# A change to a kernel

A Trainium2 kernel in raw Bass. Each change is traced through the code before it is run; then its result is given, and at the end why.

## The inputs

From the reference program:

~~~python
D_MODEL = 1024
BATCH = 1
SEQ = 512
DEPTH = 2
CTX_LEN = 256
GRID_W = 64
HEAD_DIM = 64
N_HEADS_A = 8
N_KV_A = 2
N_HEADS_B = 8
N_KV_B = 2
WINDOW = 128
BLOCK = 128
D_FF = -(-8 * D_MODEL // (3 * 256)) * 256
ROPE_THETA = 10000.0
NORM_EPS = 1e-6
NEG_INF = -1e30
Q_A = N_HEADS_A * HEAD_DIM
KV_A = N_KV_A * HEAD_DIM
Q_B = N_HEADS_B * HEAD_DIM
KV_B = N_KV_B * HEAD_DIM
IN_SIZES = (Q_A, KV_A, KV_A, Q_B, KV_B, KV_B, D_MODEL, D_MODEL)
IN_COLS = Q_A + 2 * KV_A + Q_B + 2 * KV_B + 2 * D_MODEL
ROPE_BASE = 10000.0
RW_HEADS = 4
RW_HEAD_DIM = 64
RW_DIM = RW_HEADS * RW_HEAD_DIM
RW_DECAY_RANK = 32
RW_A_RANK = 32
RW_V_RANK = 32
RW_GATE_RANK = 64
RW_GN_EPS = 64e-5
RW_IN = 3 * RW_DIM + RW_DECAY_RANK + RW_A_RANK + RW_GATE_RANK
RET_HEADS = 4
RET_HEAD_DIM = 64
RET_DIM = RET_HEADS * RET_HEAD_DIM
RET_CHUNK = 128
RET_IN = 4 * RET_DIM
MLA_HEADS = 8
MLA_NOPE = 64
MLA_ROPE = 32
MLA_V = 64
MLA_Q_RANK = 384
MLA_KV_RANK = 256
MLA_DIM = MLA_HEADS * MLA_V
ATTN_BLOCK = 128
def setup_inputs(seed=0):
    out = dict(first_inputs(seed))
    for name, value in second_inputs(seed + 1).items():
        if name != "x":
            out[name + "_2"] = value
    return out
def setup_inputs(seed=0):
    import zlib
    import numpy as np
    out = dict(_drawn_inputs(seed))
    spreads = {}
    factors = {'b_ada': 2.802,
     'norm1_g': 8.0,
     'norm2_g': 4.044,
     'q_norm_g': 8.0,
     'k_norm_g': 8.0,
     'sink_a': 8.0,
     'rw_w2_2': 3.706,
     'rw_a0_2': 3.879,
     'rw_k_k_2': 3.875,
     'rw_gn_w_2': 2.873,
     'rw_gn_b_2': 8.0,
     'rw_v0_2': 200.0,
     'mla_q_norm_2': 7.486,
     'mla_kv_norm_2': 4.463,
     'rw_v1_2': 8.0,
     'rw_v2_2': 8.0}
    for name, (base, spread) in spreads.items():
        noise = np.random.default_rng([zlib.crc32(name.encode()), seed]).standard_normal(out[name].shape)
        drawn = base * np.exp(spread * noise) if base else spread * noise
        out[name] = jnp.asarray(drawn.astype(out[name].dtype))
    for name, factor in factors.items():
        out[name] = (out[name] * factor).astype(out[name].dtype)
    return out
~~~

## The kernel

This version passes the check below. Parts that the changes do not touch are left out, as marked.

~~~python
from contextlib import ExitStack
import numpy as np
import concourse.bass as bass
from concourse import mybir
F32 = mybir.dt.float32
F32R = mybir.dt.float32r
I32 = mybir.dt.int32
ALU = mybir.AluOpType
ACT = mybir.ActivationFunctionType
AX_X = mybir.AxisListType.X
P = 128
D = 1024
KD = D // P
S = 512
C = 256
T = S + C
DEPTH = 2
HD = 64
HEADS = 8
# ... lines 20 to 22 left out
KF = DFF // P
EPS = 1e-6
NEG = -1e30
# ... lines 26 to 28 left out
SPLIT = 2
ADA_COLS = 256
Z_KA, Z_VA, Z_KB, Z_VB, Z_QA, Z_QB, Z_GA, Z_GB = 0, 1, 2, 3, 4, 8, 12, 20
Z_TILES = 28
# ... lines 33 to 37 left out
Q_RANK, KV_RANK, NOPE, ROPE = 384, 256, 64, 32
# ... lines 39 to 56 left out
    at = 0
# ... lines 58 to 108 left out
    parts = {"final1": columns(a["final_norm_g"]), "final2": columns(a["final_norm_2"])}
# ... lines 110 to 135 left out
    before = i[:, None] < i[None, :]
# ... lines 137 to 147 left out
    before, after = np.where(i[None, :] >= i[:, None], 0.0, NEG), np.where(i[None, :] <= i[:, None], 0.0, NEG)
# ... lines 149 to 159 left out
    row, to = (i % CHUNK)[:, None], np.arange(CHUNK)[None, :]
# ... lines 161 to 179 left out
    at, where, rows = 0, {}, []
# ... lines 181 to 186 left out
    def __init__(self, sem):
        self.sem, self.base = sem, 0
    def at(self, n):
        return self.base + n
class Chain:
    def __init__(self, sem):
        self.sem, self.base, self.step, self.loop = sem, 0, 0, None
    def link(self, engine, ins):
        self.step += 1
        ins.then_inc(self.sem, 1)
        value = self.base + self.step
        engine.wait_ge(self.sem, value if self.loop is None else self.loop + value)
    def enter(self, i, per):
        self.base, self.step = self.base + self.step, 0
# ... lines 201 to 203 left out
        self.base, self.step, self.loop = self.base + times * self.per, 0, None
class Gemm:
    def __init__(self, tiles, body, units, parts, segs):
        self.tiles, self.body, self.units, self.parts, self.segs = tiles, body, units, parts, segs
        self.turns = (tiles - 2) // body if (tiles - 2) // body >= 2 else 0
# ... lines 209 to 219 left out
def build(nc, dram, where, where1, where2, where3, n_units):
    with ExitStack() as ctx:
        counts = []
        def count(name):
            counts.append(Count(ctx.enter_context(nc.semaphore(name))))
            return counts[-1]
# ... lines 226 to 228 left out
        def at(name, shape, offset=None, dt=F32):
            if offset is None:
                offset = place["end"]
                place["end"] += -(-4 * int(np.prod(shape[1:])) // 32) * 32
            return nc.alloc_sbuf_tensor_at(name, shape, dt, offset=offset, align_bytes=32), offset
        ring, _ = at("ring", [P, RING, UNIT])
        xL, _ = at("xL", [P, KD, S])
        xC, _ = at("xC", [P, KD, C])
        hL, h_at = at("hL", [P, KD, S])
        hC, _ = at("hC", [P, KD, C])
        low, _ = at("low", [P, KD * T], h_at, F32R)
        high, high_at = at("high", [P, KD * T], None, F32R)
        arena, arena_at = at("arena", [P, Z_TILES * T])
        arena_r, _ = at("arena_r", [P, Z_TILES * T], arena_at, F32R)
        small, _ = at("small", [P, sum(n for _, n in where.values())])
        const, _ = at("const", [P, sum(n for _, n in where1.values())])
        mod, _ = at("mod", [P, 48, 2])
        gain, _ = at("gain", [P, 2, KD, 2])
        eps, _ = at("eps", [P, 2])
        stat, _ = at("stat", [P, 32])
        neg_sink, _ = at("neg_sink", [P, 8])
        keep, _ = at("keep", [P, SHIFTED])
        decay_end, _ = at("decay_end", [P, 2, S // CHUNK])
        tmp, _ = at("tmp", [P, 2, T])
        work, work_at = at("work", [P, 2, T])
        rstd, _ = at("rstd", [P, 2, T])
        vtok, _ = at("vtok", [P, T // P, 2 * P])
        w_high, _ = at("w_high", [P, SPLIT, UNIT], work_at, F32R)
# ... lines 257 to 262 left out
        high_f, _ = at("high_f", [P, KD * T], high_at)
        low_f, _ = at("low_f", [P, KD * T], h_at)
        inv_rms, _ = at("inv_rms", [P, S], cond_at)
        const3, _ = at("const3", [P, sum(n for _, n in where3.values())], cond_at + 4 * S)
        inverses, _ = at("inverses", [P, 4, 2, 4, CHUNK], scan_at)
        related, _ = at("related", [P, 4, 4, CHUNK], scan_at + 8192)
        end_mix, _ = at("end_mix", [P, 4, 4, 2, CHUNK], scan_at + 12288)
        states, _ = at("states", [P, S // CHUNK, 2, CHUNK], scan_at + 20480)
        early, _ = at("early", [P, 4, 4, CHUNK], h_at)
        reads, _ = at("reads", [P, 4, 4, CHUNK], h_at + 4096)
        start_mix, _ = at("start_mix", [P, 4, 4, 2, CHUNK], h_at + 8192)
# ... lines 274 to 278 left out
        high_ready = count("high_ready")
        low_ready = count("low_ready")
# ... lines 281 to 292 left out
        pool_ready = count("pool_ready")
# ... lines 294 to 299 stand in the diff
            at, _ = where[name]
            return small[:, at + n:at + n + w]
        def con(name):
            at, n = where1[name]
# ... lines 304 to 310 stand in the diff
            def load(u, c, i):
                slot = (first + c) % RING
                src = weights[bass.ds(u, 1)].rearrange("a p c -> (a p) c") if i is not None else weights[u]
                if i is not None or u >= RING:
                    sync.wait_ge(unit_free.sem, u - RING + 1)
                sync.dma_start(ring[:, slot, :], src).then_inc(landed[slot].sem, 16)
# ... lines 317 to 328 left out
        def split_unit(act, dve, v, c, i, turns, w_high=w_high, w_low=w_low, SPLIT=SPLIT):
            slot, place = (stream["split"] + c) % SPLIT, (stream["used"] + c) % RING
            if act:
                wait_unit(act, stream["used"] + c, turns, i)
                if i is not None or stream["split"] + c >= SPLIT:
                    act.wait_ge(split_used.sem, v + (stream["split"] + 1 - SPLIT))
                act.activation(w_high[:, slot, :], ring[:, place, :], ACT.Copy).then_inc(unit_high.sem, 1)
            if dve:
# ... lines 337 to 357 stand in the diff
                if u < g.total + g.beyond and not (t == 0 and j in g.done):
                    split_unit(act, dve, u, u, None, 0)
        def gemm_tensor(pe, g, inner=(), late=None):
            assert not g.turns or (g.body * g.units) % RING == 0
            def emit(t, c, i):
# ... lines 363 to 367 left out
                for p, part in enumerate(g.parts):
                    for n, (unit, kt, k) in enumerate(part):
                        v = g.first + c * g.units + unit
# ... lines 371 to 377 stand in the diff
                        products = [(w, x) for w, x in ((hi_w, 1), (hi_w, 2), (lo_w, 1))]
                        for m, (w, x) in enumerate(products):
# ... lines 380 to 391 left out
        def wait_tile(engine, g, t):
            engine.wait_ge(split_used.sem, t * g.units + (stream["split"] + g.first + g.units))
# ... lines 394 to 420 left out
        K8 = [[(0, k, k) for k in range(KD)]]
        def segments(both):
            return [(0, S), (1, C)] if both else [(0, S)]
        CONST2 = Z_TILES * T - sum(n for _, n in where2.values())
        hiL = high[:, 0:KD * S].rearrange("p (k t) -> p k t", t=S)
        hiC = high[:, KD * S:].rearrange("p (k t) -> p k t", t=C)
        loL = low[:, 0:KD * S].rearrange("p (k t) -> p k t", t=S)
        loC = low[:, KD * S:].rearrange("p (k t) -> p k t", t=C)
        def split_h(both, L, Cc):
            return [[(L[:, k, :], hiL[:, k, :], loL[:, k, :])] +
                    ([(Cc[:, k, :], hiC[:, k, :], loC[:, k, :])] if both else []) for k in range(KD)]
# ... lines 432 to 457 left out
        class Modulation:
            gpsimd = sync = None
            BANK_AT = 7 * BANK
            def __init__(self, l, block0, blocks, when, places=()):
                self.l, self.block0, self.blocks, self.when, self.places = l, block0, blocks, when, places
                self.units = 2 * blocks
                assert len(when) == self.units and blocks <= 16
                self.last = when[-1]
                self.hooks = self.last + 4
# ... lines 467 to 500 left out
            def scalar_parts(self, act, t):
                if t == self.last + 1:
                    act.wait_ge(ada_used.sem, ada_used.at(self.units))
                    act.activation(rows[:, :], ps[:, self.BANK_AT:self.BANK_AT + ADA_COLS], ACT.Copy).then_inc(rows_out.sem, 1)
# ... lines 505 to 508 left out
            def finish_columns(self, dve, groups, sets):
# ... lines 510 to 519 left out
                first = 24 * g + KD
# ... lines 521 to 534 left out
        class ModulationBeside(Modulation):
            def __init__(self, l, block0, blocks, when, halves, after=None):
                super().__init__(l, block0, blocks, when)
                self.halves = halves
                self.sets, self.earlier = (1, after.units) if after else (0, 0)
                assert len(halves) <= 5 and self.earlier % len(halves) == 0
            def landed(self, n):
# ... lines 542 to 548 stand in the diff
                    src = dram["ada"][(self.l * 6 * D // ADA_COLS + self.block0) * 2 + n]
                    for m, half in enumerate(self.halves[n % len(self.halves)]):
                        sync.dma_start(half, src[:, m * 512:m * 512 + 512]).then_inc(self.landed(n).sem, 16)
# ... lines 552 to 571 left out
            def scalar_parts(self, act, i):
                if i == self.last + 1:
# ... lines 574 to 576 left out
                    act.activation(rows[:, :], ps[:, self.BANK_AT:self.BANK_AT + ADA_COLS], ACT.Copy).then_inc(rows_out.sem, 1)
                elif i == self.last + 2:
                    act.wait_ge(groups_in.sem, groups_in.at(self.sets + 1))
                    act.activation(rows[:, 0:64], ps[:, self.BANK_AT + ADA_COLS:self.BANK_AT + ADA_COLS + 64],
                                   ACT.Copy).then_inc(groups_out.sem, 1)
# ... lines 582 to 595 left out
            def _(sync):
                sync.dma_start(small[:, :], dram["small"]).then_inc(params_in.sem, 16)
                sync.dma_start(const[:, :], dram["const1"]).then_inc(params_in.sem, 16)
                sync.dma_start(cond[:, :, :], dram["cond"]).then_inc(params_in.sem, 16)
                sync.dma_start(xL[:, :, :], dram["x"]).then_inc(tokens_in.sem, 16)
                sync.dma_start(xC[:, :, :], dram["ctx"]).then_inc(tokens_in.sem, 16)
                first_mod.sync(sync)
                load_units(sync, RING)
                sync.wait_ge(params_in.sem, 48)
            @block.tensor
            def _(pe):
                pe.wait_ge(left_s.sem, 1)
                for t in range(first_mod.hooks):
                    first_mod.tensor_parts(pe, t)
            @block.vector
            def _(dve):
                dve.memset(eps[:, 0:1], EPS).then_inc(left_v.sem, 1)
                dve.memset(eps[:, 1:2], 64e-5).then_inc(left_v.sem, 1)
                dve.wait_ge(params_in.sem, 48)
                dve.tensor_tensor(col("attn0", 0, KD), col("final1", 0, KD), col("attn0", 0, KD), ALU.mult)
                for t in range(first_mod.hooks):
                    first_mod.vector_parts(dve, t)
            @block.scalar
            def _(act):
                act.wait_ge(params_in.sem, 48)
                act.activation(cond[:, :, :], cond[:, :, :], ACT.Silu).then_inc(left_s.sem, 1)
                act.wait_ge(tokens_in.sem, 32)
                for k in range(KD):
                    squares(act, k, [(0, S, xL), (S, C, xC)])
                for t in range(first_mod.hooks):
                    first_mod.scalar_parts(act, t)
            @block.gpsimd
            def _(pool):
                sum_squares(pool, T)
        first_mod.finish()
        left_v.base, left_s.base, params_in.base = 2, 1, 48
# ... lines 632 to 640 left out
                def _(pe):
                    mean_of_squares(pe, [(0, 0, S)])
                @block.scalar
                def _(act):
                    act.wait_ge(pe_ready.sem, pe_ready.at(1))
                    act.activation(rstd[:, 0, 0:S], bank(0), ACT.Abs_reciprocal_sqrt, bias=eps[:, 0:1]).then_inc(act_ready.sem, 1)
                @block.vector
                def _(dve):
                    dve.wait_ge(act_ready.sem, act_ready.at(1))
                    inverse_root(dve, rstd[:, 0, 0:S], bank(0), EPS, rstd[:, 1, 0:S])
                    for k in range(KD):
                        dve.scalar_tensor_tensor(xL[:, k, :], xL[:, k, :], gain_of(k), rstd[:, 0, 0:S], ALU.mult, ALU.mult)
# ... lines 653 to 657 left out
            def __init__(self, both, gain_of, shift_of=None):
                self.both, self.gain_of, self.shift_of = both, gain_of, shift_of
                self.total = T if both else S
                self.mean = ps[:, 6 * BANK:6 * BANK + self.total]
                self.segs = [(0, S, xL, hL)] + ([(S, C, xC, hC)] if both else [])
# ... lines 663 to 727 left out
            def __init__(self, gain_of, halves, twice=None):
                self.gain_of, self.halves, self.twice = gain_of, halves, twice
            def split(self):
                return [[(xL[:, k, :], *self.halves(k))] for k in range(KD)]
            def high(self, act, k, own):
                act.activation(self.halves(k)[0], xL[:, k, :], ACT.Copy, scale=self.gain_of(k)).then_inc(high_ready.sem, 1)
            def low(self, dve, k, own):
                hi, lo = self.halves(k)
                dve.wait_ge(high_ready.sem, high_ready.at(own + k + 1))
                dve.scalar_tensor_tensor(lo, xL[:, k, :], self.gain_of(k), hi.bitcast(F32), ALU.mult,
                                         ALU.subtract).then_inc(low_ready.sem, 1)
# ... lines 739 to 795 left out
        class FirstFinal:
            sync = scalar = None
            def gpsimd(self, pool):
                pool.wait_ge(vec_ready.sem, vec_ready.at(2))
                for k in range(KD):
                    chain_g.link(pool, pool.tensor_scalar(xL[:, k, :], xL[:, k, :], col("final1", k), None, ALU.mult))
                    pool.tensor_tensor(xL[:, k, :], xL[:, k, :], first_root[:, :], ALU.mult)
# ... lines 803 to 813 stand in the diff
                    first += g.tiles * g.units
# ... lines 815 to 822 left out
            def tensor(self, pe):
# ... lines 824 to 826 left out
                for g in self.gemms:
                    gemm_tensor(pe, g, self.inner, late)
                    finish_gemm(g)
# ... lines 830 to 837 stand in the diff
                        if self.normed and self.normed.late and t == 0 and g.first == 0:
# ... lines 839 to 843 left out
                self.evict.vector_end(dve, self.gemms[-1])
# ... lines 845 to 852 stand in the diff
                        if self.normed and self.normed.late and t == 0 and g.first == 0:
# ... lines 854 to 871 left out
            def advance(self):
# ... lines 873 to 878 left out
                if self.evict not in self.inner:
                    self.evict.finish()
                if self.beside:
# ... lines 882 to 889 stand in the diff
                c.base = base
            stream.update(at_start)
            for stage in stages:
# ... lines 893 to 899 left out
                elif name == "scalar":
                    stage.scalar(engine)
                else:
# ... lines 903 to 919 stand in the diff
                    run(sync, "sync", stages, saved)
                @block.tensor
                def _(pe):
                    run(pe, "tensor", stages, saved)
                @block.vector
                def _(dve):
                    run(dve, "vector", stages, saved)
                @block.scalar
                def _(act):
                    run(act, "scalar", stages, saved)
# ... lines 930 to 935 stand in the diff
                pass
# ... lines 937 to 940 left out
            def sums(self, pool, g):
# ... lines 942 to 944 left out
        class ToZ(Evict):
# ... lines 946 to 949 left out
            def scalar(self, act, g, t, c):
                if g.on_scalar:
                    wait_tile(act, g, t)
                    act.activation(z[:, bass.ds(t + g.z0, 1), S:T].rearrange("p a t -> p (a t)"),
                                   bank(4 * (c % 2) + 1, C), ACT.Copy).then_inc(left_s.sem, 1)
        def input_projection(l, normed):
            gemms = []
# ... lines 957 to 965 left out
        class Heads:
# ... lines 967 to 972 left out
            def __init__(self, l):
                self.l, self.both = l, l == 0
                self.square, self.root, self.part = (z[:, Z_GB + 5 + n, :] for n in range(3))
                self.of_norm, self.of_turn = list(self.normed), list(self.turned)
# ... lines 977 to 1068 left out
            def finish(self):
                for c, n in ((values_turned, 2), (values_out, 2), (sq_out, 5), (mean_in, 5), (mean_read, 5), (root_out, 5), (normed_out, 5),
# ... lines 1071 to 1080 stand in the diff
                return e * 1024 + (i % 2 * BANK if pairs[i]["keys"] <= BANK else 0)
            def clear_of(i):
# ... lines 1083 to 1089 left out
            with nc.Block() as block:
                @block.sync
                def _(sync):
                    for part in beside:
                        part.sync_parts(sync)
                @block.tensor
                def _(pe):
                    def scores(i):
                        pair = pairs[i]
                        for e in range(2):
                            if clear_of(i):
                                pe.wait_ge(exp_out.sem, exp_out.at(2 * (clear_of(i) - 1) + e + 1))
                            if pair["wide"] or e:
# ... lines 1103 to 1107 left out
                                if pair["wide"]:
                                    mm.then_inc(scores_in.sem, 1)
                        if not pair["wide"]:
                            mm.then_inc(scores_in.sem, 2)
                    def turn(j):
                        pair = pairs[j]
# ... lines 1114 to 1120 left out
                                mm = pe.transpose(ps[:, to:to + P], probs[:, j % 3, e, m * P:m * P + P], con("ident"))
                            mm.then_inc(turned_in.sem, 1)
# ... lines 1123 to 1130 stand in the diff
                                mm = pe.matmul(ps[e * HD:e * HD + HD, O_AT:O_AT + P], pair["values"][e][m],
                                               probs[:, j % 3, e, m * P:m * P + P], start=(m == 0 and not beside),
                                               stop=(m == tiles - 1), skip_group_check=bool(beside))
                        mm.then_inc(heads_in.sem, 1)
                    for i in range(n + 2):
# ... lines 1136 to 1139 left out
                        for part in beside:
                            if part.busy(i):
                                pe.wait_ge(heads_out.sem, heads_out.at(max(i - 2, 0) + 1))
# ... lines 1143 to 1146 left out
                def _(dve):
                    def maxima(i):
                        pair = pairs[i]
                        st, keys = stat[:, 8 * (i % 4):8 * (i % 4) + 8], pair["keys"]
                        for e in range(2):
                            dve.wait_ge(scores_in.sem, scores_in.at(2 * i + e + 1))
# ... lines 1153 to 1159 left out
                                dve.tensor_scalar(st[:, 2 + e:3 + e], st[:, e:e + 1], -scale, pair["sink"][e][1],
                                                  ALU.mult, ALU.min).then_inc(max_out.sem, 1)
# ... lines 1162 to 1164 left out
                    def normalize(j):
                        pair, st = pairs[j], stat[:, 8 * (j % 4):8 * (j % 4) + 8]
                        dve.wait_ge(exp_out.sem, exp_out.at(2 * j + 2))
                        if pair["sink"] is not None:
                            dve.wait_ge(sinks_out.sem, sinks_out.at(sinks(j + 1)))
# ... lines 1170 to 1182 left out
                def _(act):
                    def copy(j, e):
                        keys = pairs[j]["keys"]
                        act.wait_ge(turned_in.sem, turned_in.at(2 * j + 2))
                        act.activation(probs[:, j % 3, e, 0:keys], ps[:, turned_at(j, e):turned_at(j, e) + keys],
                                       ACT.Copy).then_inc(turned_out.sem, 1)
                    def exponent(i, e):
                        pair, st = pairs[i], stat[:, 8 * (i % 4):8 * (i % 4) + 8]
                        keys = pair["keys"]
                        act.wait_ge(max_out.sem, max_out.at(2 * i + e + 1))
                        if i >= 3:
                            act.wait_ge(heads_in.sem, heads_in.at(i - 2))
# ... lines 1195 to 1197 left out
                    def sink(i):
                        pair, st = pairs[i], stat[:, 8 * (i % 4):8 * (i % 4) + 8]
                        for e in range(2):
                            ins = act.activation(st[:, 6 + e:7 + e], pair["sink"][e][0], ACT.Exp, bias=st[:, 2 + e:3 + e])
                        ins.then_inc(sinks_out.sem, 1)
                    def heads(j):
                        act.wait_ge(heads_in.sem, heads_in.at(j + 1))
                        return act.activation(pairs[j]["y"], ps[:, O_AT:O_AT + P], ACT.Copy)
                    def clear():
                        return act.activation(ps[:, O_AT:O_AT + P], con("ident"), ACT.Copy, scale=0.0)
                    if beside:
                        clear().then_inc(heads_out.sem, 1)
                    for i in range(n + 2):
# ... lines 1211 to 1215 left out
                        if 0 <= i - 1 < n:
                            copy(i - 1, 0)
# ... lines 1218 to 1235 stand in the diff
            halves = (slice(0, HD), slice(HD, 2 * HD))
            ctx_tiles = [S // P, S // P + 1]
            def v_of(branch, e, tiles):
                return [z[:, (Z_VA, Z_VB)[branch], m * P + e * HD:m * P + e * HD + HD] for m in tiles]
            for pair in range(4):
                sink = [(col(f"sink{l}", pair + 4 * e), neg_sink[:, pair + 4 * e:pair + 4 * e + 1]) for e in range(2)]
                for n in range(S // P):
                    near = [m for m in (n - 1, n) if m >= 0]
                    after = [n + 1] if n + 1 < S // P else []
                    w = len(near) * P
                    scores = [[(z[r, Z_QA + pair, n * P:n * P + P], z[r, Z_KA, near[0] * P:near[0] * P + w], 0, w),
                               (z[r, Z_QA + pair, n * P:n * P + P], z[r, Z_KA, S:T], w, C)] +
                              [(z[r, Z_QA + pair, n * P:n * P + P], z[r, Z_KA, m * P:m * P + P], w + C, P) for m in after]
                              for r in halves]
# ... lines 1250 to 1272 stand in the diff
                    gate = z[:, z0 + t, 0:width]
                    ins = act.activation(gate, gate, ACT.Sigmoid)
# ... lines 1275 to 1277 left out
            def high(self, act, g, k):
                act.wait_ge(left_v.sem, left_v.at(k + 1))
                for src, hi, lo in self.halves(k, len(g.segs) == 2):
                    ins = act.activation(hi, src, ACT.Copy)
                ins.then_inc(high_ready.sem, 1)
# ... lines 1283 to 1289 stand in the diff
            def vector(self, dve, g, t, c):
                wait_tile(dve, g, t)
# ... lines 1292 to 1308 left out
        class Residual(Evict):
            def __init__(self, gate, later=None):
                self.gate, self.later = gate, later
# ... lines 1312 to 1318 stand in the diff
            def vector(self, dve, g, t, c):
                wait_tile(dve, g, t)
                for s, w in g.segs:
                    x = (xL, xC)[s][:, t, :]
                    gate = 1.0 if self.gate is None else mod[:, self.gate + t, s:s + 1]
# ... lines 1324 to 1333 stand in the diff
                else:
                    sum_squares(pool, T if len(g.segs) == 2 else S)
        class Swiglu(Evict):
            third_unit = True
            def __init__(self, halves, after, scaled=False):
                self.halves, self.after, self.scaled = halves, after, scaled
                self.third_unit = after < KF
            def high(self, act, k):
                for src, hi, lo in self.halves[k]:
# ... lines 1343 to 1349 stand in the diff
            def scalar(self, act, g, t, c):
# ... lines 1351 to 1400 left out
            def finish(self):
                if self.scaled:
# ... lines 1403 to 1409 stand in the diff
            g.split, g.on_scalar = split, on_scalar
            return g
        def mlp(both, gate, normed, halves, after, beside=None, later=None):
            gates = gemm(KF, 2, 2, [[(0, k, k) for k in range(KD)], [(1, k, k) for k in range(KD)]], segments(both),
                         normed.split() if normed.late else split_h(both, hL, hC), not normed.late)
            down = gemm(KD, 4, 3, [[(k // 8, k % 8, k) for k in range(KF)]], segments(both), halves)
            return [Stage([gates], Swiglu(halves, after, normed.late), normed, beside),
                    Stage([down], Residual(gate, later))]
# ... lines 1418 to 1425 left out
        class Trig:
            def __init__(self):
                self.pos_i, self.pos_f, self.ang, self.turns, self.part, *self.red = (
                    arena[:, KF * S + n * S:KF * S + (n + 1) * S] for n in range(9))
                assert KF * S + 9 * S <= CONST2
            def sync(self, sync):
                sync.wait_ge(split_used.sem, stream["split"])
# ... lines 1433 to 1463 left out
            def finish(self):
                params_in.base += 48
# ... lines 1466 to 1472 stand in the diff
            spans += [hC[:, 4 * n:4 * n + 4, :].rearrange("p k t -> p (k t)") for n in range(2)]
# ... lines 1474 to 1494 stand in the diff
        v_first = hC[:, 0:4, :].rearrange("p (a b) t -> p a (b t)", a=2)
# ... lines 1496 to 1509 left out
        class Prepare(Evict):
            def __init__(self, l):
                self.l = l
                self.low = low_f[:, 0:2 * UNIT].rearrange("p (u x) -> p u x", u=2)
                self.R, self.K, self.V = (z2[:, n:n + 2, :] for n in (Z2_R, Z2_K, Z2_V))
                self.t0, self.t1 = other[:, 0], other[:, 1]
                self.rank_v = first_root[0:RW_V, :]
            def scalar(self, act, g, t, c):
                if t < SHIFTED:
# ... lines 1519 to 1521 left out
                    act.activation(tmp[:, t % 2, 1:S + 1], z2[:, t, :], ACT.Copy,
                                   scale=col(f"mu{self.l}", t)).then_inc(mixed.sem, 1)
# ... lines 1524 to 1533 left out
            def sync_parts(self, sync, t):
                if t == 0:
                    sync.wait_ge(split_used.sem, stream["split"])
                    first = 0 if self.l == 0 else 1
                    for u in range(1 + (self.l > 0)):
                        sync.dma_start(self.low[:, u, :], dram["low_rank"][first + u]).then_inc(low_rank_in.sem, 16)
            def tensor_parts(self, pe, t):
                l, low = self.l, self.low
# ... lines 1542 to 1709 left out
            def __init__(self, l):
                self.l = l
# ... lines 1712 to 1752 left out
        def rwkv_scan(l):
# ... lines 1754 to 1770 left out
            SOLVED, STEPS, CHAIN_AT = (7, 7, 7, 2), (6, 6, 4, 2), 6 * BANK + 384
# ... lines 1772 to 2078 left out
            def __init__(self, tiles, rows, rot, cos, sin, banks):
                self.tiles, self.rows, self.rot, self.cos, self.sin = tiles, rows, rot, cos, sin
                self.banks = [ps[0:rows, b * BANK:b * BANK + S] for b in banks]
# ... lines 2082 to 2110 left out
        def mixers(l):
# ... lines 2112 to 2116 left out
            QR, ROTATE, QN, KN, VN = (1, 2), (3, 4), range(5, 9), range(9, 13), range(13, 17)
# ... lines 2118 to 2131 left out
            K_TOK, V_TOK, SCORES, SUMS, Y, MEAN = 0, 2, (4, 0), 2, 4, 0
# ... lines 2133 to 2145 left out
            with nc.Block() as block:
                @block.sync
                def _(sync):
                    load_units(sync, u0 + 5 + RING)
# ... lines 2150 to 2324 left out
                def _(dve):
# ... lines 2326 to 2381 left out
                    sums = bank(SUMS, 3 * P).rearrange("p (n j d) -> p n j d", n=3, j=2)
# ... lines 2383 to 2406 left out
            for c, n in ((fin_p, 2), (fin_s, 2), (fin_v, 2), (ret_tok, 3), (ret_k, 1), (ret_vout, 1), (ret_s, 2), (ret_p, 2),
# ... lines 2408 to 2413 stand in the diff
                for n in (0, 3, 1, 2):
                    keys = (n + 1) * P
# ... lines 2416 to 2423 stand in the diff
            return arena_r[:, (KF + k) * S:(KF + k + 1) * S], arena_r[:, (KF + KD + k) * S:(KF + KD + k + 1) * S]
        assert (KF + 2 * KD) * S <= CONST2
        def second_projection(l, normed, beside=None):
# ... lines 2427 to 2432 left out
        for l in range(DEPTH):
            rwkv_scan(l)
            mixers(l)
            mla(l)
# ... lines 2437 to 2444 stand in the diff
            project(stages)
        norm(lambda k: col("final2", k))
        with nc.Block() as block:
            @block.sync
            def _(sync):
                sync.dma_start(dram["out"], xL[:, :, :]).then_inc(out_sent.sem, 16)
                sync.wait_ge(out_sent.sem, 16)
# ... lines 2452 to 2458 left out
    parts = constants2()
# ... lines 2460 to 2470 left out
def program(nc, arrays, where, where1, where2, where3):
    dram = {name: nc.dram_tensor(f"in_{name}", v.shape, mybir.dt.from_np(v.dtype), kind="ExternalInput").ap()
            for name, v in arrays.items()}
    dram["out"] = nc.dram_tensor("out_0", [P, KD, S], F32, kind="ExternalOutput").ap()
# ... lines 2475 to 2483 left out
~~~

## The check

Each version is built for the chip and then run in the instruction-level simulator with its race detector on. The run must end, and the outputs must be finite and agree with the reference within bounds. A version can fail by a data race, a semaphore race, a deadlock, NaN or inf, wrong values, a read of memory that it has not written, or a refusal by the build. The simulator fills memory that was never written with NaN and refuses most reads of bytes that still belong to an earlier tile.

## Change 1, to the kernel above

~~~diff
--- before.py
+++ after.py
@@ -294,6 +294,7 @@
         act_second = count("act_second")
         chain_v, chain_s, chain_g = chain("chain_v"), chain("chain_s"), chain("chain_g")
         z = arena[:, :].rearrange("p (n t) -> p n t", t=T)
+        z_r = arena_r[:, :].rearrange("p (n t) -> p n t", t=T)
         hidL = arena[:, 0:KF * S].rearrange("p (n t) -> p n t", t=S)
         hidC = arena[:, KF * S:KF * T].rearrange("p (n t) -> p n t", t=C)
         def col(name, n=0, w=1):
@@ -304,7 +305,7 @@
             return const[:, at:at + n]
         def bank(n, w=BANK):
             return ps[:, n * BANK:n * BANK + w]
-        stream = {"used": 0, "sent": 0, "split": 0}
+        stream = {"used": 0, "sent": 0, "split": 0, "ready": False}
         def load_units(sync, upto):
             first, upto = stream["sent"], min(upto, n_units)
             weights = dram["weights"]
@@ -337,21 +338,6 @@
                 dve.wait_ge(unit_high.sem, v + (stream["split"] + 1))
                 dve.tensor_tensor(w_low[:, slot, :], ring[:, place, :], w_high[:, slot, :].bitcast(F32),
                                   ALU.subtract).then_inc(unit_free.sem, 1)
-        def split_first(act, dve, gemms):
-            tiles = gemms[0].split
-            for k, parts in enumerate(tiles):
-                if k in (0, 4):
-                    split_unit(act, dve, k // 4, k // 4, None, 0)
-                for src, hi, lo in parts:
-                    if act:
-                        ins = act.activation(hi, src, ACT.Copy)
-                if act:
-                    ins.then_inc(high_ready.sem, 1)
-                if dve:
-                    dve.wait_ge(high_ready.sem, high_ready.at(k + 1))
-                    for src, hi, lo in parts:
-                        ins = dve.tensor_tensor(lo, src, hi.bitcast(F32), ALU.subtract)
-                    ins.then_inc(low_ready.sem, 1)
         def split_ahead(act, dve, g, t):
             for j in range(2, 2 + g.units):
                 u = g.first + t * g.units + j
@@ -371,7 +357,7 @@
                         if v not in seen:
                             seen.add(v)
                             pe.wait_ge(unit_free.sem, t * g.units + (stream["used"] + g.first + unit + 1))
-                        if c == 0 and g.first == 0:
+                        if c == 0 and g.first == 0 and not g.made:
                             pe.wait_ge(low_ready.sem, low_ready.at(k + 1))
                         slot = (stream["split"] + v) % SPLIT
                         hi_w, lo_w = (w[:, slot, kt * P:kt * P + P] for w in (w_high, w_low))
@@ -542,7 +528,7 @@
                 return ada_landed[n % len(self.halves)]
             def sync_parts(self, sync):
                 if self.sets:
-                    sync.wait_ge(scores_in.sem, scores_in.at(64))
+                    sync.wait_ge(heads_in.sem, heads_in.at(32))
                 for n in range(self.units):
                     if self.earlier + n >= len(self.halves):
                         sync.wait_ge(ada_used.sem, ada_used.at(max(self.earlier, self.earlier + n - len(self.halves) + 1)))
@@ -803,11 +789,13 @@
             def finish(self):
                 pass
         class Stage:
-            def __init__(self, gemms, evict, normed=None, beside=None, inner=(), split_here=False):
+            def __init__(self, gemms, evict, normed=None, beside=None, inner=(), made=False):
                 self.gemms, self.evict, self.normed, self.beside, self.inner = gemms, evict, normed, beside, inner
-                self.split_here = split_here
+                self.made = made
                 self.total = sum(g.tiles * g.units for g in gemms)
                 self.first = self.last = False
+                for g in gemms:
+                    g.made, g.own = made, 0 if made else len(g.split)
                 first = 0
                 for g in gemms:
                     g.first, g.total, g.turns = first, self.total, 0
@@ -830,8 +818,9 @@
             def vector(self, dve):
                 if self.normed and not self.normed.late:
                     self.normed.vector(dve, self.gemms, self.first)
-                elif self.split_here:
-                    split_first(None, dve, self.gemms)
+                elif self.made and not stream["ready"]:
+                    for u in range(2):
+                        split_unit(None, dve, u, u, None, 0)
                 for g in self.gemms:
                     for t in range(g.tiles):
                         split_ahead(None, dve, g, t)
@@ -845,8 +834,9 @@
             def scalar(self, act):
                 if self.normed and not self.normed.late:
                     self.normed.scalar(act, self.gemms, self.first)
-                elif self.split_here:
-                    split_first(act, None, self.gemms)
+                elif self.made and not stream["ready"]:
+                    for u in range(2):
+                        split_unit(act, None, u, u, None, 0)
                 for g in self.gemms:
                     for t in range(g.tiles):
                         split_ahead(act, None, g, t)
@@ -882,8 +872,8 @@
                     self.beside.finish()
                 stream["used"] += self.total
                 stream["split"] += self.total
-                high_ready.base += len(self.gemms[0].split)
-                low_ready.base += len(self.gemms[0].split)
+                high_ready.base += self.gemms[0].own
+                low_ready.base += self.gemms[0].own
         def run(engine, name, stages, saved):
             bases, at_start = saved
             for c, base in zip(counts, bases):
@@ -903,17 +893,17 @@
                     stage.gpsimd(engine)
                 left_v.base, left_s.base = here
                 stage.advance()
-        def project(stages):
+        def project(stages, ahead=False):
             stages[0].first = stages[-1].last = True
             for stage in stages:
                 for g in stage.gemms:
-                    g.beyond, g.done = (0 if stage.last else 2), ()
+                    g.beyond, g.done = (0 if stage.last and not ahead else 2), ()
                 if stage.normed:
                     stage.normed.first = stage.first
             for stage, after in zip(stages, stages[1:]):
                 if stage.evict.third_unit:
                     after.gemms[0].done = (2,)
-            saved = [c.base for c in counts], {"used": stream["used"], "split": stream["split"]}
+            saved = [c.base for c in counts], {name: stream[name] for name in ("used", "split", "ready")}
             with nc.Block() as block:
                 @block.sync
                 def _(sync):
@@ -930,6 +920,7 @@
                 @block.gpsimd
                 def _(pool):
                     run(pool, "gpsimd", stages, saved)
+            stream["ready"] = ahead
         class Evict:
             third_unit, gpsimd = False, None
             def scalar(self, act, g, t, c):
@@ -1071,10 +1062,10 @@
                              (turn_in, 10), (turn_sin, 10), (turn_out, 10)):
                     c.base += n
         scores_in, max_out, exp_out, probs_out = (count(n) for n in ("scores_in", "max_out", "exp_out", "probs_out"))
-        sinks_out = count("sinks_out")
+        sinks_out, heads_copied = count("sinks_out"), count("heads_copied")
         turned_in, turned_out, heads_in, heads_out = (count(n) for n in ("turned_in", "turned_out", "heads_in", "heads_out"))
         probs = at("probs", [P, 3, 2, T], high_at)[0]
-        def attention(pairs, scale, beside=()):
+        def attention(pairs, scale, beside=(), more=()):
             n = len(pairs)
             T_AT, O_AT = 2048, 3584 + 384
             def scores_at(i, e):
@@ -1123,8 +1114,10 @@
                     def values(j):
                         pair = pairs[j]
                         pe.wait_ge(turned_out.sem, turned_out.at(2 * j + 2))
-                        if j or beside:
-                            pe.wait_ge(heads_out.sem, heads_out.at(j + bool(beside)))
+                        if beside:
+                            pe.wait_ge(heads_out.sem, heads_out.at(j + 1))
+                        elif j:
+                            pe.wait_ge(heads_copied.sem, heads_copied.at(j))
                         tiles = pair["keys"] // P
                         for m in range(tiles):
                             for e in range(2):
@@ -1218,18 +1211,29 @@
                             copy(i - 1, 1)
                         if i >= 2:
                             ins = heads(i - 2)
+                            ins.then_inc(heads_copied.sem, 1)
                             for part in beside:
                                 part.scalar_parts(act, i)
+                            act.wait_ge(heads_copied.sem, heads_copied.at(i - 1))
                             if beside:
-                                chain_s.link(act, ins)
-                                ins = clear()
-                            ins.then_inc(heads_out.sem, 1)
+                                clear().then_inc(heads_out.sem, 1)
+                @block.gpsimd
+                def _(pool):
+                    def split(y, hi, lo):
+                        chain_g.link(pool, pool.tensor_copy(hi, y))
+                        pool.tensor_tensor(lo, y, hi.bitcast(F32), ALU.subtract)
+                    for parts in more:
+                        split(*parts)
+                    for j, pair in enumerate(pairs):
+                        pool.wait_ge(heads_copied.sem, heads_copied.at(j + 1))
+                        split(pair["y"], *pair["halves"])
             for part in beside:
                 part.finish()
+            heads_copied.base += n
             heads_out.base += bool(beside)
             sinks_out.base += sinks(n)
             for c, m in ((scores_in, 2), (max_out, 2), (exp_out, 2), (probs_out, 2), (turned_in, 2), (turned_out, 2),
-                         (heads_in, 1), (heads_out, 1)):
+                         (heads_in, 1), (heads_out, int(bool(beside)))):
                 c.base += m * n
         def pairs1(l):
             pairs, own = [], []
@@ -1250,23 +1254,26 @@
                     keys = w + C + len(after) * P
                     first = 0 if n else P
                     pairs.append({"scores": scores, "mask": con("mask_band")[:, first:first + keys], "keys": keys,
-                                  "wide": False, "sink": sink, "y": hL[:, pair, n * P:n * P + P],
+                                  "wide": False, "sink": sink, "y": hL[:, pair, n * P:n * P + P], "halves": (z_r[:, Z_QA + pair, n * P:n * P + P], loL[:, pair, n * P:n * P + P]),
                                   "values": [v_of(0, e, near + ctx_tiles + after) for e in range(2)]})
                     pairs.append({"scores": [[(z[r, Z_QB + pair, n * P:n * P + P], z[r, Z_KB, 0:S], 0, S),
                                               (z[r, Z_QB + pair, n * P:n * P + P], z[r, Z_KB, S:T], S, C)] for r in halves],
                                   "mask": None, "keys": T, "wide": False, "sink": None, "y": hL[:, 4 + pair, n * P:n * P + P],
+                                  "halves": (z_r[:, Z_QB + pair, n * P:n * P + P], loL[:, 4 + pair, n * P:n * P + P]),
                                   "values": [v_of(1, e, range(T // P)) for e in range(2)]})
                 for n in range(C // P if l == 0 else 0):
                     for branch, (zq, zk) in enumerate(((Z_QA, Z_KA), (Z_QB, Z_KB))):
                         own.append({"scores": [[(z[r, zq + pair, S + n * P:S + n * P + P], z[r, zk, S:T], 0, C)] for r in halves],
                                     "mask": None, "keys": C, "wide": False, "sink": sink if branch == 0 else None,
                                     "y": hC[:, 4 * branch + pair, n * P:n * P + P],
+                                    "halves": (z_r[:, zq + pair, S + n * P:S + n * P + P],
+                                               loC[:, 4 * branch + pair, n * P:n * P + P]),
                                     "values": [v_of(branch, e, ctx_tiles) for e in range(2)]})
             return pairs + own
         class Merge(Evict):
             def halves(self, k, both):
-                parts = [(z[:, Z_GA + k, 0:S], z_r[:, k, 0:S], z_r[:, Z_GA + k, 0:S])]
-                return parts + ([(z[:, Z_GA + k, S:T], z_r[:, k, S:T], z_r[:, Z_GA + k, S:T])] if both else [])
+                parts = [(z[:, Z_GA + k, 0:S], hiL[:, k, :], z_r[:, Z_GA + k, 0:S])]
+                return parts + ([(z[:, Z_GA + k, S:T], hiC[:, k, :], z_r[:, Z_GA + k, S:T])] if both else [])
             def scalar(self, act, g, t, c):
                 width = S + C * (len(g.segs) - 1)
                 for z0 in (Z_GA, Z_GB):
@@ -1283,7 +1290,7 @@
             def scalar_end(self, act, g):
                 self.high(act, g, KD - 1)
             def low(self, dve, g, k):
-                dve.wait_ge(high_ready.sem, high_ready.at(len(g.split) + k + 1))
+                dve.wait_ge(high_ready.sem, high_ready.at(g.own + k + 1))
                 for src, hi, lo in self.halves(k, len(g.segs) == 2):
                     ins = dve.tensor_tensor(lo, src, hi.bitcast(F32), ALU.subtract)
                 ins.then_inc(low_ready.sem, 1)
@@ -1312,7 +1319,7 @@
             def scalar(self, act, g, t, c):
                 act.wait_ge(left_v.sem, left_v.at(t + 1))
                 if self.later:
-                    self.later.high(act, t, len(g.split))
+                    self.later.high(act, t, g.own)
                     self.later.squares(act, t)
                 else:
                     squares(act, t, stream_segs(len(g.segs) == 2))
@@ -1324,10 +1331,10 @@
                     ins = dve.scalar_tensor_tensor(x, bank(4 * (c % 2) + s, w), gate, x, ALU.mult, ALU.add)
                 ins.then_inc(left_v.sem, 1)
                 if self.later and t:
-                    self.later.low(dve, t - 1, len(g.split))
+                    self.later.low(dve, t - 1, g.own)
             def vector_end(self, dve, g):
                 if self.later:
-                    self.later.low(dve, KD - 1, len(g.split))
+                    self.later.low(dve, KD - 1, g.own)
             def sums(self, pool, g):
                 if self.later:
                     self.later.sum_squares(pool)
@@ -1343,7 +1350,7 @@
                     ins = act.activation(hi, src, ACT.Copy)
                 ins.then_inc(high_ready.sem, 1)
             def low(self, dve, g, k):
-                dve.wait_ge(high_ready.sem, high_ready.at(len(g.split) + k + 1))
+                dve.wait_ge(high_ready.sem, high_ready.at(g.own + k + 1))
                 for src, hi, lo in self.halves[k]:
                     ins = dve.tensor_tensor(lo, src, hi.bitcast(F32), ALU.subtract)
                 ins.then_inc(low_ready.sem, 1)
@@ -1403,7 +1410,6 @@
                     for c in (gate_scaled, silu_out, hidden_out):
                         c.base += KF
         gate_scaled, silu_out, hidden_out = (count(n) for n in ("gate_scaled", "silu_out", "hidden_out"))
-        z_r = arena_r[:, :].rearrange("p (n t) -> p n t", t=T)
         first_root = arena[:, 21 * S:22 * S]
         def gemm(tiles, body, units, parts, segs, split, on_scalar=False):
             g = Gemm(tiles, body, units, parts, segs)
@@ -1466,7 +1472,7 @@
                 trig_in.base += 4
         def first_projection(l):
             return input_projection(l, Norm(True, lambda k, s: gain[:, 0, k, s:s + 1], lambda k, s: mod[:, k, s:s + 1]))
-        project([first_projection(0)])
+        project([first_projection(0)], True)
         for l in range(DEPTH):
             both = l == 0
             spans = [high_f[:, 6 * T:], *(tmp[:, :, :].rearrange("p a t -> p (a t)")[:, n:n + UNIT] for n in (0,))]
@@ -1474,21 +1480,22 @@
             places = [(m[:, 0:512], m[:, 512:1024]) for m in spans]
             if both:
                 rest = ModulationBeside(l, 8, 16, [1 + n for n in range(32)], places)
-                queries = [(z[:, Z_QA + n, 0:S], z[:, Z_QA + n + 1, 0:S]) for n in range(0, 8, 2)]
-                ahead = ModulationBeside(1, 0, 8, [36 + n * 12 // 16 for n in range(16)], queries, rest)
+                again = places[0:2] + [(z[:, n, 0:S], z[:, n + 1, 0:S]) for n in (Z_KA, Z_KB)]
+                ahead = ModulationBeside(1, 0, 8, [36 + n * 12 // 16 for n in range(16)], again, rest)
                 attention(pairs1(l), HD ** -0.5, [rest, ahead])
             else:
                 attention(pairs1(l), HD ** -0.5, [ModulationBeside(l, 8, 16, [1 + n * 28 // 32 for n in range(32)], places)])
             sums = Merge()
             merge = gemm(KD, 4, 1, [[(0, k, k) for k in range(4)], [(0, 4 + k, 4 + k) for k in range(4)]],
-                         segments(both), split_h(both, hL, hC))
+                         segments(both), [[(None, z_r[:, Z_QA + k, 0:S], loL[:, k, :])] +
+                                          ([(None, z_r[:, Z_QA + k, S:T], loC[:, k, :])] if both else []) for k in range(KD)])
             out = gemm(KD, 4, 1, K8, segments(both), [sums.halves(k, both) for k in range(KD)])
             out.z0 = 0
-            chain1 = [Stage([merge], sums, split_here=True), Stage([out], Residual(16))]
+            chain1 = [Stage([merge], sums, made=True), Stage([out], Residual(16))]
             normed = Norm(both, lambda k, s: gain[:, 1, k, s:s + 1], lambda k, s: mod[:, 24 + k, s:s + 1])
             halves, after = split_hidden("both" if both else "context")
             if both:
-                project(chain1 + mlp(both, 40, normed, halves, after) + [first_projection(1)])
+                project(chain1 + mlp(both, 40, normed, halves, after) + [first_projection(1)], True)
         Z2 = Z2_TILES * S
         assert KF * S <= CONST2 and Z2 + 6 * 2 * S <= CONST2
         z2 = arena[:, 0:Z2].rearrange("p (n t) -> p n t", t=S)
@@ -2408,6 +2415,7 @@
                          (ret_kv, 1), (ret_r, 1), (ret_q, 1), (ret_y, 1), (ret_end, 2), (up_in, 17 - len(last)),
                          (up_out_v, len(by_v)), (up_out_s, len(by_s)), (rope_cos, 2), (keys_rotated, 1)):
                 c.base += n
+        z2_r = arena_r[:, 0:Z2].rearrange("p (n t) -> p n t", t=S)
         def mla(l):
             pairs = []
             for h in range(0, HEADS, 2):
@@ -2416,8 +2424,9 @@
                     pairs.append({"scores": [[(q_m[h + e][:, n * P:n * P + P], k_m[:, h + e, 0:keys], 0, keys)] for e in range(2)],
                                   "mask": con("mask_band")[:, 5 * P - keys:5 * P], "keys": keys, "wide": True, "sink": None,
                                   "values": [[v_m[:, m, (h + e) * HD:(h + e) * HD + HD] for m in range(n + 1)] for e in range(2)],
-                                  "y": hL[:, 4 + h // 2, n * P:n * P + P]})
-            attention(pairs, (NOPE + ROPE) ** -0.5)
+                                  "y": hL[:, 4 + h // 2, n * P:n * P + P],
+                                  "halves": (z2_r[:, h, n * P:n * P + P], loL[:, 4 + h // 2, n * P:n * P + P])})
+            attention(pairs, (NOPE + ROPE) ** -0.5, more=[(hL[:, k, :], z2_r[:, HEADS + k, :], loL[:, k, :]) for k in range(4)])
         def late_norm(name, l, halves):
             return LateNorm(lambda k: col(f"{name}{l}", k), halves)
         def spare(k):
@@ -2437,8 +2446,8 @@
             inner_norm = late_norm("ffn", l, spare)
             next_norm = late_norm("attn", l + 1, spare) if l + 1 < DEPTH else None
             halves, after = split_hidden("alone")
-            stages = [Stage([gemm(KD, 4, 1, K8, segments(False), split_h(False, hL, hC))], Residual(None, inner_norm),
-                            split_here=True)]
+            operand = [[(None, z2_r[:, HEADS + k if k < 4 else 2 * (k - 4), :], loL[:, k, :])] for k in range(KD)]
+            stages = [Stage([gemm(KD, 4, 1, K8, segments(False), operand)], Residual(None, inner_norm), made=True)]
             stages += mlp(False, None, inner_norm, halves, after, None, next_norm)
             if next_norm:
                 stages.append(second_projection(l + 1, next_norm))
~~~

### Trace

1. Hunks in order.
- `z_r` is defined earlier, same view. `stream` gains `"ready"`.
- `split_first` goes, with its `high_ready` and `low_ready` increments.
- `gemm_tensor` skips the `low_ready` wait when `g.made`.
- `ModulationBeside.sync_parts` waits `heads_in.at(32)` instead of `scores_in.at(64)`.
- `Stage` gets `made` and `g.own`; two units are split unless `ready`; bases advance by `own`. `project` gets `ahead`.
- `attention` gets `heads_copied`, `more` and a gpsimd body; `heads_out` counts only with `beside`.
- `pairs1` and `mla` gain `"halves"`. `Merge.halves` puts hi in `hiL`/`hiC`.
- `len(g.split)` becomes `g.own`. `ahead` lands in `again` instead of `queries`. `merge` and the mla output GEMM read `z_r`/`z2_r` and `loL`.

2. Does the in-place split spoil its input? `low` lies at `h_at`, as `hL` does. `loL` is `low[:, 0:KD*S]`, the bytes of `hL`; `loC` starts at KD*S = 4096 floats, and `hC` is allocated straight after `hL`'s 16384 bytes, so it covers `hC`. The Pool copies `hi <- y`, then writes `lo = y - hi` over `y`. The second reads the first's output; `chain_g.link` increments on the copy and waits before the subtract. The skill's GPSIMD page says consecutive Pool instructions are not a barrier between cores; here a wait stands between, and each core stays on its own partitions. Split j+1 touches other columns. Operands are SBUF only, so the engine rule holds.

3. Is `y` there when the Pool reads it? ACT: `ins = heads(i - 2)`, `ins.then_inc(heads_copied.sem, 1)`. Pool: `wait_ge(heads_copied.sem, heads_copied.at(j + 1))`. For j=0 it waits 1, for j=16 it waits 17, for j=31 it waits 32. Only ACT increments, in order. Closed by that wait.

4. Are the queries dead when hi overwrites them? Pair j's scores read `z[r, Z_QA + pair, n*P:...]` for both halves, and no other pair names those columns: branch B uses `Z_QB`, own pairs use S onward. The order is scores(j), values(j) incrementing `heads_in`, ACT waiting `heads_in.at(j + 1)`, then `heads_copied`. The skill says matmuls complete in program order, so the score read precedes the Pool write.

5. The O_AT region, with `beside`. First clear gives `heads_out` 1. `values(0)` waits `at(1)`. At i=2, ACT does heads(0), `heads_copied`=1, scalar parts, waits `heads_copied.at(1)`, clears, `heads_out`=2. `values(1)` waits `at(2)`. Middle, i=20: heads(18), wait 19, clear gives 20; `values(19)` waits 20. The parts' wait `heads_out.at(max(i-2,0)+1)` keeps its old meaning. Without `beside`, `values(j)` waits `heads_copied.at(j)`, met by heads(j-1). Bases: `heads_copied += n`; `heads_out` adds 1+n with beside and 0 without, matching its increments. No cycle: ACT's wait is on its own earlier instruction.

6. Can the new ada landing places still be in use? Four pairs, four n, two branches give 32 latent pairs before `own`. `again` is two old places plus `z[:, Z_KA, 0:S]` with `Z_VA`, and `Z_KB` with `Z_VB`. Own pairs read `z[r, zk, S:T]` and value tiles 4 and 5, columns 512 to 767, outside 0:S. Latent scores and values are finished at `heads_in` 32, since values(31) follows scores(31) on PE. The two old places also need `ada_used.at(32)`: n=0..3 wait 32, n=4 waits 33, n=15 waits 44. `heads_in` 32 arrives around i=33, before the first hook at 36, so no hang. The visible spans number four, and 32 % 4 = 0 satisfies the assert.

7. Ready counts. Merge is made, `own`=0. `Merge.high(k)` increments `high_ready`; low waits `high_ready.at(0+k+1)`. Stage advance adds 0, so `out` waits `low_ready.at(k+1)`, exactly Merge's k-th increment; k=7 waits 8. `out.own`=8, advance adds 8, as before. Mla: `Residual` passes `g.own`=0 to `LateNorm`, whose wait is k+1, and the gates stage then waits from the same base. For ordinary gemms `own` is `len(g.split)`. The count closes with no leftover.

8. Merge's outputs. Old hi `z_r[:, k]`, k=0..7, would cover `Z_QA` tiles 4..7, which merge now reads; `hiL` replaces it. Merge no longer reads `hiL`, and `probs` (6T floats of `high`) and the `high_f[:, 6*T:]` span ended with attention's block. Lo in `Z_GA` is unchanged. Then Norm writes `hiL` for the MLP: can `out` still be reading it? Norm needs the mean over all eight x tiles, and the last comes after `wait_tile` for `out`'s last tile, so the reads are over.

9. Weights split ahead. With `ahead`, `beyond` is 2: last tile t gives u up to total+1, so units total and total+1 are split, waiting `split_used` for slot reuse. After advance these are units 0 and 1, and the next project starts `split_ahead` at u=2. `stream["ready"]` is saved and restored per engine and set after the block. PE waits `unit_free` at `used + first + unit + 1`, already counted. Whether sync has sent those units in the earlier block lies in the left-out `Stage` lines; `load_units(sync, u0 + 5 + RING)` in mixers shows the lookahead habit. The l=1 project call is left out too; mla finds `ready` False if that call took the default, then splits its own two units.

10. Do the two split units survive attention? `w_high` sits at `work_at`, 2*1024 floats, over `work` (1536) and 512 floats of `rstd`. `w_low`'s place is left out. Printed attention lines use `probs`, `stat`, `z`, `hL`, `tmp` spans; none names `work` or `rstd`. The mask step and Modulation's row buffer are left out, so this cannot be decided outright. Nothing printed conflicts.

11. Mla halves. `z2_r[:, h, n*P...]`, h=0,2,4,6, is written after pair (h, n) is copied; `more` writes `z2_r[:, 8..11]` at block start from `hL` 0..3, produced by the mixers' block. The placement of `q_m`, `k_m` and `v_m` is left out; if any sits in tiles 8..11 this races. The chosen `HEADS + k` suggests queries in 0..7 and free tiles after. The operand reads 8+k for k<4 and 2*(k-4) otherwise, matching the writes. `LateNorm` writes `spare` at S-tiles 22 to 37, clear of tiles 0..11 that the GEMM still reads.

12. New names: operand tuples carry `None` at index 0, while products use indices 1 and 2, so it is never touched in printed lines. `z_r` and `z2_r` are written as F32R by the Pool before PE reads them across the block end, and `loL` likewise.

13. Weighing: the counters and aliases trace clean. The riskiest new access is the Pool overwriting query columns and `hL` in place, closed by `pool.wait_ge(heads_copied.sem, heads_copied.at(j + 1))` and the link. What remains is unseen placement (mla tiles 8..11, weight slots during attention). The forecast is a pass.

Verdict before the run: it passes the check (chance of passing: 75 in 100).

### Result

The version passed the check. It also gave the right result on a Trainium2 chip.

## Why change 1 passed

A near version read memory that it had not written, or went out of bounds:

~~~text
RuntimeError: Attempt to read data for sbuf tensor low_54 (id: 11) accessed memory that's potentially conflicting with
  - hL_52 (line 233, 
~~~

From that version to this one (the hunks that bear on the fault; one other is left out):

~~~diff
--- before.py
+++ after.py
@@ -1220,12 +1220,12 @@
                 @block.gpsimd
                 def _(pool):
-                    def split(y, hi):
+                    def split(y, hi, lo):
                         chain_g.link(pool, pool.tensor_copy(hi, y))
-                        pool.tensor_tensor(y.bitcast(F32R), y, hi.bitcast(F32), ALU.subtract)
-                    for y, hi in more:
-                        split(y, hi)
+                        pool.tensor_tensor(lo, y, hi.bitcast(F32), ALU.subtract)
+                    for parts in more:
+                        split(*parts)
                     for j, pair in enumerate(pairs):
                         pool.wait_ge(heads_copied.sem, heads_copied.at(j + 1))
-                        split(pair["y"], pair["hi"])
+                        split(pair["y"], *pair["halves"])
             for part in beside:
                 part.finish()
@@ -1255,10 +1255,10 @@
                     first = 0 if n else P
                     pairs.append({"scores": scores, "mask": con("mask_band")[:, first:first + keys], "keys": keys,
-                                  "wide": False, "sink": sink, "y": hL[:, pair, n * P:n * P + P], "hi": z_r[:, Z_QA + pair, n * P:n * P + P],
+                                  "wide": False, "sink": sink, "y": hL[:, pair, n * P:n * P + P], "halves": (z_r[:, Z_QA + pair, n * P:n * P + P], loL[:, pair, n * P:n * P + P]),
                                   "values": [v_of(0, e, near + ctx_tiles + after) for e in range(2)]})
                     pairs.append({"scores": [[(z[r, Z_QB + pair, n * P:n * P + P], z[r, Z_KB, 0:S], 0, S),
                                               (z[r, Z_QB + pair, n * P:n * P + P], z[r, Z_KB, S:T], S, C)] for r in halves],
                                   "mask": None, "keys": T, "wide": False, "sink": None, "y": hL[:, 4 + pair, n * P:n * P + P],
-                                  "hi": z_r[:, Z_QB + pair, n * P:n * P + P],
+                                  "halves": (z_r[:, Z_QB + pair, n * P:n * P + P], loL[:, 4 + pair, n * P:n * P + P]),
                                   "values": [v_of(1, e, range(T // P)) for e in range(2)]})
                 for n in range(C // P if l == 0 else 0):
@@ -1267,5 +1267,6 @@
                                     "mask": None, "keys": C, "wide": False, "sink": sink if branch == 0 else None,
                                     "y": hC[:, 4 * branch + pair, n * P:n * P + P],
-                                    "hi": z_r[:, zq + pair, S + n * P:S + n * P + P],
+                                    "halves": (z_r[:, zq + pair, S + n * P:S + n * P + P],
+                                               loC[:, 4 * branch + pair, n * P:n * P + P]),
                                     "values": [v_of(branch, e, ctx_tiles) for e in range(2)]})
             return pairs + own
@@ -2425,6 +2426,6 @@
                                   "values": [[v_m[:, m, (h + e) * HD:(h + e) * HD + HD] for m in range(n + 1)] for e in range(2)],
                                   "y": hL[:, 4 + h // 2, n * P:n * P + P],
-                                  "hi": z2_r[:, h, n * P:n * P + P]})
-            attention(pairs, (NOPE + ROPE) ** -0.5, more=[(hL[:, k, :], z2_r[:, HEADS + k, :]) for k in range(4)])
+                                  "halves": (z2_r[:, h, n * P:n * P + P], loL[:, 4 + h // 2, n * P:n * P + P])})
+            attention(pairs, (NOPE + ROPE) ** -0.5, more=[(hL[:, k, :], z2_r[:, HEADS + k, :], loL[:, k, :]) for k in range(4)])
         def late_norm(name, l, halves):
             return LateNorm(lambda k: col(f"{name}{l}", k), halves)
~~~

The easiest place to break is the in-place split: `hL` and `low` both start at `h_at`, so `loL` names the bytes that hold `y`. The checker tracks which tensor name owns bytes, and the merge and mla operands read those bytes as `loL[:, k, :]`.

In this version `heads` writes `y` under `hL`. The Pool copies it to `hi`, and `chain_g.link` makes the Pool wait for that copy. Then `pool.tensor_tensor(lo, y, hi.bitcast(F32), ALU.subtract)` writes under `low`, with `lo` coming from `"halves"`. The matmul that follows therefore reads `low` bytes last written as `low`.

The near version wrote `y.bitcast(F32R)`: same address and dtype, but still tensor `hL`. Its message says a read of `low_54` met memory "potentially conflicting with" `hL_52`. The reading instruction is not printed; likely it is the merge matmul on `loL`, the first such operand after attention.

The deciding rule, that most reads must be under the name that last wrote the bytes, comes from the message and the check's description, not from a skill page. The order needed for the in-place write rests on `pool.wait_ge(heads_copied.sem, heads_copied.at(j + 1))`, with `heads_copied` incremented by the copy itself. On the chip the near version's in-place subtract would write the same bytes; that was not run.

The trace in hindsight. The forecast was right. Step 12 decided it, by noting that `loL` is written by the Pool before PE reads it; step 2 supplied the shared address, and steps 3 and 4 the order. The trace did not state that after a write through `y.bitcast(F32R)` the read of `low` would have been refused, so the ownership risk was closed only in passing.

Recounted: `ada_used` waits of 32, 33 and 44; `heads_out` 20 after i=20; spare tiles 22 to 37.

Step 9 (sending of the two units), step 10 (`w_low`, mask step) and step 11 (`q_m`, `k_m`, `v_m`) rested on left-out lines. The pass settles these doubts for the simulator; the right chip result shows no harm in that run.

To carry over. When a change writes a result in place over bytes that a later instruction reads through an aliased tensor, check that the write goes out under the name the reader uses. A bitcast of the old tensor keeps the old name.
